# A change to a kernel

A Trainium2 kernel in raw Bass. Each change is traced through the code before it is run; then its result is given, and at the end why.

## The inputs

From the reference program:

~~~python
D_MODEL = 1024
BATCH = 1
SEQ = 512
DEPTH = 2
D_FF = 2816
MLSTM_HEADS = 4
MLSTM_HEAD_DIM = 64
MLSTM_WIDTH = MLSTM_HEADS * MLSTM_HEAD_DIM
MLSTM_CHUNK = 64
SSM_HEADS = 8
SSM_HEAD_DIM = 64
SSM_WIDTH = SSM_HEADS * SSM_HEAD_DIM
SSM_STATE = 128
SSM_GROUPS = 2
SSM_CONV = 4
SSM_CONV_DIM = SSM_WIDTH + 2 * SSM_GROUPS * SSM_STATE
SSM_CHUNK = 128
DIFF_HEADS = 4
DIFF_QK_DIM = 32
DIFF_V_DIM = 64
DIFF_WIDTH = DIFF_HEADS * DIFF_V_DIM
Q_BLOCK = 128
REL_BUCKETS = 32
REL_MAX_DIST = 128
D_MIX = MLSTM_WIDTH + SSM_WIDTH + DIFF_WIDTH
IN_SPLIT_SIZES = (MLSTM_WIDTH, MLSTM_WIDTH, MLSTM_WIDTH, MLSTM_WIDTH, MLSTM_HEADS, MLSTM_HEADS,
                  SSM_WIDTH, SSM_CONV_DIM, SSM_HEADS,
                  2 * DIFF_HEADS * DIFF_QK_DIM, 2 * DIFF_HEADS * DIFF_QK_DIM, DIFF_WIDTH)
D_IN = sum(IN_SPLIT_SIZES)
NORM_EPS = 1e-6
DEPTH_2 = 1
GRID_W = 64
CTX_LEN = 256
MIX_WIDTH = D_MODEL
DN_WIDTH = MIX_WIDTH // 2
DN_HEADS = 4
DN_HEAD_DIM = DN_WIDTH // DN_HEADS
def setup_inputs(seed=0):
    out = dict(first_inputs(seed))
    for name, value in second_inputs(seed + 1).items():
        if name != "x":
            out[name + "_2"] = value
    return out
def setup_inputs(seed=0):
    import zlib
    import numpy as np
    out = dict(_drawn_inputs(seed))
    spreads = {}
    factors = {'ssm_conv_b': 5.277,
     'ctx_2': 6.973,
     'c_ctx_2': 8.0,
     'b_mod_2': 8.0,
     'norm1_2': 8.0,
     'norm2_2': 8.0,
     'a_log_2': 3.73,
     'dn_norm_2': 8.0,
     'pool_scale_2': 4.297,
     'norm_f_2': 2.827}
    for name, (base, spread) in spreads.items():
        noise = np.random.default_rng([zlib.crc32(name.encode()), seed]).standard_normal(out[name].shape)
        drawn = base * np.exp(spread * noise) if base else spread * noise
        out[name] = __import__('jax').numpy.asarray(drawn.astype(out[name].dtype))
    for name, factor in factors.items():
        out[name] = (out[name] * factor).astype(out[name].dtype)
    return out
~~~

## The kernel

This version passes the check below. Parts that the changes do not touch are left out, as marked.

~~~python
import math
import numpy as np
import concourse.bass as bass
import concourse.mybir as mybir
from concourse.alu_op_type import AluOpType as ALU
F32 = mybir.dt.float32
FR = mybir.dt.float32r
U32 = mybir.dt.uint32
ACT = mybir.ActivationFunctionType
AX = mybir.AxisListType.X
T = 512
D = 1024
# ... lines 13 to 19 left out
SLOT = 2048
CONSTS = ["ident", "one", "b32", "GT", "LE", "LT", "GE", "NEGU", "I2"]
def const_arrays():
    p = np.arange(128)[:, None]
    j = np.arange(128)[None, :]
    c = {
        "ident": p == j, "one": np.ones((128, 128)), "b32": (p // 32 == j // 32) / 32.0,
        "GT": p > j, "LE": p <= j, "LT": p < j, "GE": p >= j,
        "NEGU": np.where(p <= j, 0.0, BIG), "I2": p % 64 == j % 64,
# ... lines 29 to 37 left out
    bucket = np.where(n < 16, n, np.minimum(large, 31))
    oh = ((bucket[None, :] == np.arange(32)[:, None]) & (rel >= 0)[None, :]).astype(np.float32)
    neg = np.tile(np.where(rel < 0, np.float32(-BIG), np.float32(0.0)), (128, 1))
    box = np.zeros((4, 512, 512), np.float32)
    for g, w in enumerate((2, 4, 8, 16)):
# ... lines 43 to 49 left out
        cnt = ((hr - lr)[:, None] * (hc - lc)[None, :]).astype(np.float64).reshape(512)
        K = np.kron(R, C) / cnt[:, None] - np.eye(512)
        box[g] = K.T
    box = box.reshape(4, 4, 128, 512).transpose(0, 2, 1, 3).reshape(4, 128, 2048)
    return k, sel.reshape(4, 512), oh, neg.astype(np.float32), np.ascontiguousarray(box)
# ... lines 55 to 61 left out
    out, at = {}, 0
# ... lines 63 to 66 left out
class Count:
    def __init__(self, nc, name, k):
        self.sem, self.n, self.value, self.k = nc.alloc_semaphore(name), 0, {}, k
    def tick(self, key, by=1):
        self.n += by
        assert self.value.setdefault(key, self.n) == self.n, key
        return self.sem, by
    def at(self, key):
        return self.sem, (self.value.get(key, 1) if self.k.counting else self.value[key])
class Part:
    def __init__(self, count, name):
        self.count, self.name = count, name
    def tick(self, key, by=1):
        return self.count.tick((self.name, key), by)
    def at(self, key):
        return self.count.at((self.name, key))
class Eng:
    def __init__(self, h):
        self.h, self.seen = h, {}
    def wait_ge(self, *points):
        for sem, v in points:
            if self.seen.get(sem.name, 0) < v:
                self.seen[sem.name] = v
                self.h.wait_ge(sem, v)
class Quiet:
    def __getattr__(self, name):
        return lambda *a, **kw: self
class Ring:
    def __init__(self, k, name, slots, before=None):
        self.slots, self.count, self.released = slots, 0, {}
        self.landed = [k.count(f"{name}{i}") for i in range(len(slots))]
        self.before = before or {}
    def reserve(self, m):
        self.count += m
        return self.count - m
    def place(self, n):
        return n % len(self.slots)
    def last(self, n):
        return n - len(self.slots)
    def free(self, e, n):
        i = self.place(n)
        if n >= len(self.slots):
            for c, key in self.released.get(self.last(n), ()):
                e.wait_ge(c.at(key))
        else:
            for c, key in self.before.get(i, ()):
                e.wait_ge(c.at(key))
    def load(self, e, n, src, w=SLOT):
        i = self.place(n)
        self.free(e, n)
        e.h.dma_start(self.slots[i][:, 0:w], src).then_inc(*self.landed[i].tick(n, 16))
    def at(self, n):
        return self.landed[self.place(n)].at(n)
# ... lines 120 to 128 stand in the diff
    def last(self, n):
        m = n - len(self.slots)
        return self.turns[m] if m < len(self.turns) else n - len(self.turns)
    def load(self, e, n, src):
        i, c = self.place(n), 0
        self.free(e, n)
        for part in self.slots[i]:
# ... lines 136 to 141 stand in the diff
                return part[:, c * 512:c * 512 + 512]
            c -= part.shape[1] // 512
def mm(e, out, l, r, start=True, stop=True):
    return e.h.matmul(out, l, r, start=start, stop=stop)
def mm3(e, out, l, r, start, stop):
    mm(e, out, l[0], r[0], start, False)
    mm(e, out, l[0], r[1], False, False)
    return mm(e, out, l[1], r[0], False, stop)
def tt(e, out, a, b, op):
    return e.h.tensor_tensor(out, a, b, op)
def ts(e, out, a, s1, op0, s2=None, op1=None):
    if op1 is None:
        return e.h.tensor_scalar(out, a, s1, None, op0)
    return e.h.tensor_scalar(out, a, s1, s2, op0, op1)
def stt(e, out, a, s, b, op0, op1):
    return e.h.scalar_tensor_tensor(out, a, s, b, op0, op1)
def act(e, out, a, f, bias=0.0, scale=1.0, acc=None):
    if acc is not None:
        return e.h.activation(out, a, f, bias=bias, scale=scale, accum_out=acc)
    return e.h.activation(out, a, f, bias=bias, scale=scale)
def v3(ap, a):
    return ap.rearrange("p (a b) -> p a b", a=a)
def v4(ap, a, b):
    return ap.rearrange("p (a b c) -> p a b c", a=a, b=b)
class Space:
    def __init__(self, *regions):
        self.regions, self.used = regions, [0] * len(regions)
    def get(self, n):
        n = (n + 7) // 8 * 8
        for i, r in enumerate(self.regions):
            if self.used[i] + n <= r.shape[1]:
                self.used[i] += n
                return r[:, self.used[i] - n:self.used[i]]
        raise MemoryError(n)
class Kernel:
    def __init__(self, nc, A, out_x):
        self.nc, self.A, self.out_x, self.counting = nc, A, out_x, True
        self.counts, self.top, self.where, self.nbuf, self.unit_log = {}, 0, {}, 0, []
        self.NM = 53000
        self.memu = nc.alloc_sbuf_tensor_at("memu", [128, 192], U32, offset=MEM_AT + 4 * self.NM)
        self.bank = [nc.alloc_psum_tensor(f"ps{i}", [128, 512], F32) for i in range(8)]
        al = self.al
        self.ring = Ring(self, "w_landed", [al(SLOT) for _ in range(NSLOT)])
        self.kst = al(128 * len(CONSTS))
        self.K = {n: self.kst[:, i * 128:(i + 1) * 128] for i, n in enumerate(CONSTS)}
        self.CO = {n: i * 128 for i, n in enumerate(CONSTS)}
        self.sel = al(512)
        self.coff, cn = offsets(COLS)
        self.roff, rn = offsets(ROWS)
        self.cols, self.oms = al(cn), al(16)
        self.rowsf = al(max(rn, SLOT))
        self.rows = self.rowsf[:, 0:rn]
        self.MOD = v3(al(96), 48)
        self.A1, self.A2, self.Ac = al(8), al(8), al(8)
        self.ms, self.warm = al(8), al(8)
        self.sw = v3(self.fr(al(1024)), 32)
        self.swh, self.swl = self.sw[:, :, 0:16], self.sw[:, :, 16:32]
        self.xT = v3(al(4096), 8)
        self.hTf = al(4096)
        self.hT = v3(self.hTf, 8)
        self.rstd = al(512)
        self.b4f = al(2048)
        self.bias4 = v3(self.b4f, 4)
        self.ctxS = v3(al(1024), 8)
        self.two = [al(512), al(512)]
        self.nacc = self.rstd
        self.low = al(4096)
        self.units = al(3 * 2048)
        self.base = self.top
        self.w_hi, self.w_lo, self.w_used = self.count("w_hi"), self.count("w_lo"), self.count("w_used")
        self.dram = nc.dram_tensor
        self.hd = nc.dram_tensor("h_scratch", [T, D], F32)
        self.idd = nc.dram_tensor("idx_scratch", [1024], U32)
        self.vd = nc.dram_tensor("val_scratch", [1024], F32)
        self.Fd = nc.dram_tensor("F_scratch", [4, 128, 640], F32)
# ... lines 217 to 220 left out
    def at(self, a, n, dt=F32):
        h = self.nc.alloc_sbuf_tensor_at(f"b{self.nbuf}", [128, n], dt, offset=MEM_AT + 4 * a)
        self.nbuf += 1
        self.where[h.name] = a
        return h[:, :]
    def al(self, n):
# ... lines 227 to 230 left out
        assert self.top <= self.NM, (self.top, self.NM)
        return self.at(a, n)
    def reset(self, to=None):
        self.top = self.base if to is None else to
    def fr(self, ap):
        return self.at(self.where[ap.tensor.name] + ap.offset, ap.shape[1], FR)
# ... lines 237 to 248 left out
class Stage:
    def __init__(self, k, kind, name):
        self.k, self.name = k, name
        self.P, self.S, self.V, self.G = (Part(k.count(f"{kind}_{n}"), name) for n in ("sums", "acts", "vecs", "pools"))
        self.ends = []
        self.two, self.nacc, self.rstd = k.two, k.nacc, k.rstd
        self.small_to = None
        self.lo = self.V
# ... lines 257 to 263 left out
class Item:
    def __init__(self, kind, n, half, src, tag, nf=8):
        self.kind, self.n, self.half, self.src, self.tag, self.nf = kind, n, half, src, tag, nf
class Dense(Stage):
    after, presplit = None, False
# ... lines 269 to 272 left out
    def add(self, kind, src, w, tag, nf=8):
        n = self.k.ring.reserve(1)
        for half in range(2):
# ... lines 276 to 290 left out
    def load_sp(self, e, i):
        it = self.items[i]
        if it.half == 0:
            self.k.ring.load(e, it.n, *it.src)
    def views(self, i):
        it, u = self.items[i], (self.g0 + i) % 3
        slot = self.k.ring.slot(it.n, it.src[1])
# ... lines 298 to 308 left out
    def split_act(self, e, i):
        hi, lo, src = self.views(i)
        e.wait_ge(self.k.ring.at(self.items[i].n))
# ... lines 312 to 317 left out
    def split_lo(self, e, i):
        hi, lo, src = self.views(i)
        e.wait_ge(self.S.at(("hi", i)))
        tt(e, lo, src, hi.bitcast(F32), ALU.subtract).then_inc(*self.lower(i).tick(("lo", i)))
        if self.items[i].half:
            self.k.ring.released[self.items[i].n] = [(self.lower(j), ("lo", j)) for j in (i - 1, i)]
# ... lines 324 to 329 left out
    def fm_pe(self, e, i, bank, n, src, ready, order=range(8)):
# ... lines 331 to 337 left out
    def tok_pe(self, e, i, bank, src, ready, tiles=(0, 1)):
        half = self.items[i].half
# ... lines 340 to 400 left out
    def scale_dve(self, e, n, src, dst, scale_col, shift_col=None, full=None, behind=()):
# ... lines 402 to 447 left out
class Begin(Dense):
    def __init__(self, k):
        super().__init__(k, "begin", "start")
        self.items = []
        self.dma = {n: k.count(f"in_{n}") for n in ("cols", "k_const")}
        self.dx = [k.count(f"in_x{i}") for i in range(4)]
        self.ends = [(self.V, ("add", 7))]
# ... lines 455 to 458 left out
    def act(self, e):
        k, A, after = self.k, self.k.A, self.after
        e.h.dma_start(k.cols, A["cols"]).then_inc(*self.dma["cols"].tick(0, 16))
        for i in range(4):
            e.h.dma_start(k.xT[:, 2 * i:2 * i + 2, :], v3(A["xt"], 8)[:, 2 * i:2 * i + 2, :]).then_inc(*self.dx[i].tick(0, 16))
        e.h.dma_start(k.kst, A["k_const"]).then_inc(*self.dma["k_const"].tick(0, 16))
# ... lines 465 to 467 left out
        e.wait_ge(self.dma["cols"].at(0))
# ... lines 469 to 475 left out
    def dve(self, e):
        k, after = self.k, self.after
        e.h.memset(k.warm, 1.0).then_inc(*self.V.tick("warm"))
        after.split_dve(e, 0)
        e.wait_ge(self.dma["cols"].at(0))
# ... lines 481 to 487 left out
class Modulation(Stage):
    def __init__(self, k, host):
        super().__init__(k, "mod", "mod")
        al, self.host = k.al, host
        self.oh, self.rb, self.neg = al(640), al(4), al(640)
        self.F = v3(al(2560), 4)
        self.smw, self.crow, self.tmp = al(512), al(2048), al(2048)
        self.load = {}
        self.dma = {n: k.count(f"in_{n}") for n in ("k_oh", "rel_bias", "k_neg", "smallw", "k_sel", "rows", "F_out", "bias", "crow")}
        self.ends = [(self.V, "Ac"), (self.dma["F_out"], 0)]
    def consts(self, e):
        e.wait_ge(self.host.before.dma["k_const"].at(0), self.dma["k_sel"].at(0), self.dma["rows"].at(0))
    def after_item(self, n):
        st = {5: [("begin", 0), ("small", 0)], 7: [("rel", 0)], 9: [("rel", 1), ("silu", 0)], 10: [("relout", 0)],
              72: [("MOD", 0)]}
        out = st.get(n, [])
        j, r = divmod(n - 11, 5)
        if 0 <= j < 12 and r < 4:
            if r % 2 == 0:
                self.load[2 * j + r // 2] = self.k.ring.reserve(1)
            out = out + [("mod", 4 * j + r)]
        return out
    def sp(self, e, name, i):
        k, A = self.k, self.k.A
        if name == "begin":
            for h in range(4):
                r = slice(32 * h, 32 * h + 32)
                e.h.dma_start(self.oh[r, :], A["k_oh"]).then_inc(*self.dma["k_oh"].tick(h - 3, 16))
                e.h.dma_start(self.rb[r, :], A["rel_bias"]).then_inc(*self.dma["rel_bias"].tick(h - 3, 16))
            e.h.dma_start(self.neg, A["k_neg"]).then_inc(*self.dma["k_neg"].tick(0, 16))
            e.h.dma_start(self.smw, A["smallw"]).then_inc(*self.dma["smallw"].tick(0, 16))
            e.h.dma_start(k.sel[0:4, :], A["k_sel"]).then_inc(*self.dma["k_sel"].tick(0, 16))
            e.h.dma_start(k.rows, A["rows"]).then_inc(*self.dma["rows"].tick(0, 16))
            e.h.dma_start(self.crow, A["crow"]).then_inc(*self.dma["crow"].tick(0, 16))
        elif name == "mod" and i % 2 == 0:
            self.k.ring.load(e, self.load[i // 2], self.k.A["wmod"][i // 2])
    def pe(self, e, name, i):
        k, B = self.k, self.k.bank
        if name == "rel":
            if i == 0:
                e.wait_ge(self.dma["k_oh"].at(0), self.dma["rel_bias"].at(0), self.host.S.at("rstd"))
# ... lines 529 to 537 left out
    def act(self, e, name, i):
        k, A = self.k, self.k.A
        if name == "small":
            e.wait_ge(self.dma["smallw"].at(0))
            e.h.copy(k.swh, v3(self.smw, 32)).then_inc(*self.S.tick("swh"))
        elif name == "silu":
            e.wait_ge(self.dma["crow"].at(0))
# ... lines 545 to 547 left out
    def dve(self, e, name, i):
# ... lines 549 to 558 left out
        elif name == "rel":
            c0, n = ((0, 512), (512, 128))[i]
            for h in range(4):
                e.wait_ge(self.P.at(("F", i, h)), self.dma["k_neg"].at(0))
# ... lines 563 to 567 left out
        elif name == "mod":
            n = self.load[i // 2]
            w = k.ring.slot(n)[:, 1024 * (i % 2):1024 * (i % 2) + 1024]
            e.wait_ge(k.ring.at(n), self.V.at("silu"))
# ... lines 572 to 577 left out
            if i % 2:
                k.ring.released[n] = [(self.V, ("mod", i, 1 if i < 16 else 0))]
# ... lines 580 to 589 left out
    def pool(self, e, name, i):
        k = self.k
        if name == "relout":
            e.wait_ge(self.V.at(("F", 1, 3)))
            e.h.dma_start(k.Fd.ap().rearrange("h p x -> p h x"), self.F).then_inc(*self.dma["F_out"].tick(0, 16))
            e.wait_ge(self.dma["F_out"].at(0))
            src = bass.AP(tensor=k.Fd, offset=127, ap=[[639, 128], [128 * 640, 4], [1, 512]])
            e.h.dma_start(k.bias4, src).then_inc(*self.dma["bias"].tick(0, 16))
# ... lines 598 to 664 left out
class Delta(Stage):
    SETUP = ("soft", "beta", "decay", "cum", "first")
    NAMES = ("ex", "kk", "tr", "lev0", "lev1", "lev2", "lev3", "lev4", "lev5", "Y", "off", "wu", "wS", "state")
    def __init__(self, k, name, nt, kT, Kt, Vt, qT, ab, O, groups, parts, al, host=None):
        super().__init__(k, "delta", name)
        self.ready, self.after = host is None, None
        self.nt, self.kT, self.Kt, self.Vt, self.qT, self.ab, self.O, self.host = nt, kT, Kt, Vt, qT, ab, O, host
        w8 = lambda: v3(k.al(8 * nt), nt)
        self.a, self.beta, self.x, self.e_, self.u, self.d = (w8() for _ in range(6))
        self.nb, self.eg, self.bg, self.tail, self.etot = (w8() for _ in range(5))
        self.m = m = len(groups[0])
        part = lambda a: [a[:, 128 * q:128 * q + 128] for q in range(m)]
        self.XB, self.kbg, self.vb, self.kt, self.P_, self.YT = (part(parts(128 * m)) for _ in range(6))
        self.nx = 128 if qT is None else 256
        self.Ex = [al(self.nx) for _ in range(m)]
        self.wT, self.uu = part(al(128 * m)), part(al(128 * m))
        self.W = part(al(128 * m)) if qT is not None else None
        self.LB = [al(192) for _ in range(m)]
        self.AI = [al(64) for _ in range(m // 2)]
        self.TT = part(al(128 * m))
        self.rounds = [(s, J) for J in groups for s in range(nt)]
        self.B = k.bank[8 - m:]
        self.last = "state" if qT is None else "out"
        s, J = self.rounds[-1]
        j = J[-1]
        self.ends = [(self.V, (s, j, self.last)), (self.P, (s, j, "state")), (self.S, (s, j, "wT")),
                     (self.G, (s, j, "kv" if self.ready else "mask"))]
# ... lines 692 to 699 left out
    def after_item(self, n):
        st = list(self.steps())
# ... lines 702 to 735 left out
    def pe_step(self, e, name, r):
        k, P, S, V, G, K = self.k, self.P, self.S, self.V, self.G, self.k.K
# ... lines 738 to 761 left out
        for j in J if name not in self.SETUP else ():
# ... lines 763 to 777 left out
            elif name == "kk":
                kh = self.kT[:, j % 4, self.cs(s, j)]
                e.wait_ge(S.at((s, j, "Ex")))
                p = mm(e, B[:, 0:128], kh, kh)
                if self.qT is not None:
                    p = mm(e, B[:, 128:256], kh, self.qT[:, j % 4, self.cs(s, j)])
# ... lines 784 to 842 left out
        P, S, V = self.P, self.S, self.V
# ... lines 844 to 862 left out
        k, P, S, V = self.k, self.P, self.S, self.V
# ... lines 864 to 929 left out
        k, P, S, V, G, K = self.k, self.P, self.S, self.V, self.G, self.k.K
# ... lines 931 to 1026 left out
        k, S, G = self.k, self.S, self.G
# ... lines 1028 to 1054 left out
class Context(Conv):
    def __init__(self, k, host):
        super().__init__(k, "ctx", "ctx")
        al, self.host = k.al, host
        self.kT, self.ab = v3(al(4 * 256), 4), v3(al(32), 2)
        hi = al(2048)
        self.Kt, self.Vt = v3(hi[:, 0:1024], 2), v3(hi[:, 1024:2048], 2)
        self.mark = k.top
        cT = al(2048)
        self.cT, self.hp = v3(cT, 8), k.parts(hi, cT, 256)
        self.two, self.rstd = [al(256), al(256)], al(256)
        self.nacc = self.rstd
        self.vT = v3(al(4 * 256), 4)
        self.conv_init(v3(al(2 * 260), 2), 256, [al(256) for _ in range(4)], 4,
                       lambda i: self.kT[:, i, :] if i < 4 else self.vT[:, i - 4, :], lambda i: 1.0 if i < 4 else None)
        self.at_item, self.n = [], None
        self.dma = k.count("in_ctx")
        self.ends = [(self.V, "S0"), (self.S, ("turn", 3)), (self.P, ("turn", 3))]
    def after_item(self, n):
        fixed = {1: [("load", 0)], 12: [("norm", 0)], 23: [("small", 0)], 24: [("small_tr", 0)],
# ... lines 1075 to 1091 left out
        src, dst = (self.kT, self.Kt) if m < 2 else (self.vT, self.Vt)
# ... lines 1093 to 1098 left out
        k, P, S, V, B = self.k, self.P, self.S, self.V, self.k.bank
# ... lines 1100 to 1125 left out
    def act(self, e, name, i):
        k, P, S, V, B = self.k, self.P, self.S, self.V, self.k.bank
        if name == "load":
            e.h.dma_start(self.cT, v3(k.A["ctxt"], 8)).then_inc(*self.dma.tick(0, 16))
        elif name == "stat":
            self.stat_act(e, i, self.cT[:, i, :], self.dma.at(0))
# ... lines 1132 to 1146 left out
        k, P, S, V, B = self.k, self.P, self.S, self.V, self.k.bank
# ... lines 1148 to 1175 left out
class FFN(Dense):
    def __init__(self, k, idx, nm, guest=None):
        super().__init__(k, "ffn", f"ffn{idx}")
        al = k.al
        k.reset()
        self.nm = nm
        self.hp = k.parts(k.hTf, k.low)
        self.ahi, self.alo = v3(k.fr(al(6 * 512)), 6), v3(k.fr(al(6 * 512)), 6)
        self.g = [al(512), al(512)]
        self.units()
        self.items, self.nt = [], 4
        self.shift = 2 if idx else 0
        self.f0 = [max(6 * grp - self.shift, 0) for grp in range(5)]
        self.mine, self.plan = [], {}
        self.guest = guest(k, self) if guest else None
        for grp in range(4):
            nf = min(self.f0[grp + 1], NF) - self.f0[grp]
            for f in range(self.f0[grp], self.f0[grp] + nf, 2):
                g, u = k.ring.reserve(1), k.ring.reserve(1)
                for h in range(2):
                    self.put(Item("fm", g, h, (k.A["wg"][idx, f // 2], SLOT), ("gate", f + h)))
                    self.put(Item("fm", u, h, (k.A["wu"][idx, f // 2], SLOT), ("up", f + h)))
            for d in range(0, 8, 2):
                n = k.ring.reserve(1)
                for h in range(2):
                    self.put(Item("down", n, h, (k.A[f"wd{idx}_{grp}"][d // 2], nf * 256), ("down", grp, d + h), nf))
        self.index = {it.tag: i for i, it in enumerate(self.items)}
        self.number()
        self.ends = [(self.V, ("add", 7)), (self.P, ("sum", self.mine[-1]))]
        if self.guest:
            self.ends = self.ends + self.guest.ends
    def put(self, item):
# ... lines 1208 to 1210 left out
        for name, j in self.guest.after_item(len(self.mine) - 1) if self.guest else ():
            if name == "item":
                if j % 2 == 0:
                    self.guest.n = self.k.ring.reserve(1)
                self.guest.at_item.append(len(self.items))
                self.items.append(Item("fm", self.guest.n, j % 2, (self.k.A["win2"][2 + j // 2], SLOT), ("item", j)))
# ... lines 1217 to 1234 left out
    def place(self, i):
        return self.mine.index(i)
    def bank(self, i):
        return self.k.bank[self.place(i) % 4]
    def read(self, i):
        tag = self.items[i].tag
        return self.V.at(tag if tag[0] == "down" else ({"gate": "g", "up": "both"}[tag[0]], tag[1]))
    def group(self, f):
        return min((f + self.shift) // 6, 3)
    def steps(self):
        yield from self.first()
        late = 3 if self.before.name == "start" else 1
        for i in range(len(self.items)):
# ... lines 1248 to 1256 left out
            for step in self.plan.get(i, ()):
# ... lines 1258 to 1268 left out
    def pe(self, e):
        k, P, S, V = self.k, self.P, self.S, self.V
        for name, i in self.steps():
            if name == "guest":
                self.guest.pe(e, *i)
            elif name == "norm":
                if self.before.name == "start":
                    e.wait_ge(self.before.dma["k_const"].at(0))
                self.norm_pe(e, k.bank[7], 512, self.before.V.at(("add", 7)))
            elif name == "sum":
# ... lines 1279 to 1283 left out
                n = self.place(i)
# ... lines 1285 to 1300 left out
    def act(self, e):
        k, P, S, V = self.k, self.P, self.S, self.V
        self.enter(e)
        for name, i in self.steps():
# ... lines 1305 to 1317 left out
            elif name == "read" and tag[0] == "up":
# ... lines 1319 to 1325 left out
                e.wait_ge(V.at(("both", f)))
# ... lines 1327 to 1335 left out
    def dve(self, e):
        k, P, S, V = self.k, self.P, self.S, self.V
        self.enter(e)
        for name, i in self.steps():
# ... lines 1340 to 1358 left out
            elif name == "read" and tag[0] == "up":
# ... lines 1360 to 1366 left out
                tt(e, t, t, self.bank(i)[:, :], ALU.mult).then_inc(*V.tick(("both", f)))
                e.wait_ge(S.at(("ahi", f)))
                tt(e, self.alo[:, fi, :], t, self.ahi[:, fi, :].bitcast(F32), ALU.subtract).then_inc(*V.tick(("alo", f)))
            elif name == "read":
# ... lines 1371 to 1374 left out
                if grp == 3:
                    for c in {0: (), 7: (6, 7)}.get(d, (d - 1,)):
# ... lines 1377 to 1380 left out
class Mixer(Dense):
    SSM = {8: (("A", 0),), 9: (("A", 1), ("B", 0)), 10: (("A", 2), ("B", 1), ("A", 3)), 11: (("B", 2), ("B", 3), ("A", 4)),
           12: (("A", 5), ("B", 4), ("A", 6)), 13: (("B", 5), ("A", 7), ("B", 6), ("B", 7))}
    WIDE = ((0, 512), (512, 896), (896, 1152), (1152, 1280))
    def __init__(self, k, l):
        super().__init__(k, "mix", f"mix{l}")
# ... lines 1387 to 1422 left out
        win = k.A["win"][l]
        for kind, name, first, n in (("fm", "xbc", 2, 4), ("fm", "qk", 0, 2), ("tok", "V1", 8, 1), ("fm", "dqk", 6, 2),
                                     ("tok", "dv", 12, 1), ("tok", "z", 10, 2), ("tok", "mo", 9, 1)):
            for i in range(n):
                self.add(kind, win[first + i], SLOT, (name, i))
        self.np = len(self.items)
        for blk in range(4):
            self.add("fm", k.A["wout"][l, blk], SLOT, ("out", blk))
# ... lines 1431 to 1467 left out
    def halved(self, i):
        return self.CUT.get(i - 1, 99) < len(list(self.behind(i - 1)))
# ... lines 1470 to 1492 left out
    def behind(self, i):
# ... lines 1494 to 1507 left out
        for which, h in self.SSM.get(i, ()):
# ... lines 1509 to 1528 left out
    def steps(self):
# ... lines 1530 to 1532 left out
        for i in range(self.np):
# ... lines 1534 to 1554 left out
            todo = list(self.behind(i))
            n = self.CUT.get(i, len(todo))
# ... lines 1557 to 1596 left out
        kind, blk, half = self.items[i].tag
# ... lines 1598 to 1624 left out
    def pe(self, e):
        k, P, S, V, G, K, B = self.k, self.P, self.S, self.V, self.G, self.k.K, self.k.bank
        for name, i in self.steps():
# ... lines 1628 to 1695 left out
            elif name == "mA":
                h, r0 = i, (i % 2) * 64
                qh, kh = self.qk[r0:r0 + 64, h // 2, :], self.qk[r0:r0 + 64, 2 + h // 2, :]
# ... lines 1699 to 1703 left out
                for s in range(4):
# ... lines 1705 to 1707 left out
                    mm(e, B[s][:, s0:512], kh[:, s0:s0 + 128], qh[:, s0:512]).then_inc(*P.tick(("qk", h, s)))
# ... lines 1709 to 1794 left out
        half = self.items[i].half
# ... lines 1796 to 1810 left out
        k, P, S, V, B = self.k, self.P, self.S, self.V, self.k.bank
# ... lines 1812 to 1844 left out
        P, S, V, B = self.P, self.S, self.V, self.k.bank
# ... lines 1846 to 1863 left out
        P, S, V, B = self.P, self.S, self.V, self.k.bank
# ... lines 1865 to 1884 left out
    def act(self, e):
        k, P, S, V, G, B = self.k, self.P, self.S, self.V, self.G, self.k.bank
        self.enter(e)
        for name, i in self.steps():
# ... lines 1889 to 2037 left out
            elif name == "parts":
                e.wait_ge(P.at(("turn", {0: 1, 6: 7}.get(i, i))))
# ... lines 2040 to 2059 left out
    def dve(self, e):
        k, P, S, V, K, B, G = self.k, self.P, self.S, self.V, self.k.K, self.k.bank, self.G
        self.enter(e)
        for name, i in self.steps():
# ... lines 2064 to 2077 left out
            elif name == "sum" and i < self.np:
# ... lines 2079 to 2084 left out
                for n in {4: (2,), 5: (3, 4), 6: (5,), 7: (6, 7)}.get(i, ()):
# ... lines 2086 to 2192 left out
        V, S, l = self.V, self.S, self.l
# ... lines 2194 to 2216 left out
        k, V, G, S = self.k, self.V, self.G, self.S
# ... lines 2218 to 2272 left out
        k, S, V = self.k, self.S, self.V
# ... lines 2274 to 2281 left out
        S, V = self.S, self.V
# ... lines 2283 to 2286 left out
        k, P, S, V, B = self.k, self.P, self.S, self.V, self.k.bank
# ... lines 2288 to 2305 left out
class Mixer2(Conv):
    def __init__(self, k):
        super().__init__(k, "mixb", "mixb")
        al = k.al
        k.reset()
        self.nt = 4
        self.qkf = al(4096)
        self.qT, self.kT = v3(self.qkf[:, 0:2048], 4), v3(self.qkf[:, 2048:4096], 4)
        self.gate, self.ab = v3(al(2048), 4), v3(al(64), 4)
        vTf, tmpf = al(2048), al(2048)
        self.vT = self.O = v3(vTf, 4)
        self.poolT = v3(tmpf, 4)
        self.utf, self.rawf = al(2048), al(2064)
        self.ut, self.mT, raw = v3(self.utf, 4), v3(self.rawf[:, 0:2048], 4), v3(self.rawf, 4)
        self.poolw = al(512)
        self.Kt, self.Vt = v3(k.low[:, 0:2048], 4), v3(k.low[:, 2048:4096], 4)
        self.units()
        self.hp = k.parts(k.hTf, k.low)
        self.conv_init(raw, 512, [tmpf[:, 512 * i:512 * i + 512] for i in range(4)], 0,
                       lambda i: (self.qT, self.kT, self.vT)[i // 4][:, i % 4, :],
                       lambda i: (128.0 ** -0.5, 1.0, None)[i // 4])
        self.dma = k.count("in_poolw")
        self.items = []
        w = k.A["win2"]
        for blk, kind in ((0, "fm"), (1, "fm"), (6, "gate"), (2, "fm"), (3, "fm"), (7, "gate"), (4, "fm"), (5, "fm"),
                          (8, "ut"), (9, "ut")):
            self.add("fm" if kind == "fm" else "tok", w[blk], SLOT, (kind, blk))
        self.number()
        self.last_gate = max(i for i, it in enumerate(self.items) if it.tag[0] == "gate")
        self.nbox = k.ring.reserve(4)
        self.ends = [(self.V, "O"), (self.S, ("mT", 3)), (self.P, ("pool", 3))]
    def sp(self, e):
        for i in range(len(self.items)):
            self.load_sp(e, i)
        for g in range(4):
            self.k.ring.load(e, self.nbox + g, self.k.A["k_box"][g])
# ... lines 2342 to 2394 left out
        kind, blk, half = self.items[i].tag
# ... lines 2396 to 2399 left out
        src, dst = (self.kT, self.Kt) if m < 4 else (self.vT, self.Vt)
        return [src[:, i, t * 128:t * 128 + 128] for i in range(4)], dst[:, t, :]
    def pe(self, e):
        k, P, S, V, B = self.k, self.P, self.S, self.V, self.k.bank
        self.enter(e)
        for name, i in self.steps():
# ... lines 2406 to 2448 left out
            elif name == "box":
                n = self.nbox + i
                bx = v3(k.ring.slot(n), 4)
                a = 2 * (i % 2)
                e.wait_ge(k.ring.at(n))
# ... lines 2454 to 2460 left out
                k.ring.released[n] = [(P, ("box", i))] + (self.delta.ends if i >= 2 else [])
            elif name == "pool":
                b = 2 * (i % 2) + 1
                e.wait_ge(S.at(("mT", i)), self.dma.at(0))
# ... lines 2465 to 2479 left out
    def act(self, e):
        k, P, S, V, B = self.k, self.P, self.S, self.V, self.k.bank
        self.enter(e)
        e.h.dma_start(self.poolw, k.A["poolw"]).then_inc(*self.dma.tick(0, 16))
# ... lines 2484 to 2520 left out
        k, P, S, V, B = self.k, self.P, self.S, self.V, self.k.bank
# ... lines 2522 to 2571 left out
class MixerOut(Dense):
    def __init__(self, k, m, delta):
        super().__init__(k, "outb", "outb")
        self.m, self.nt, self.delta = m, 4, delta
        self.ms = k.oms
        at = k.where[m.O.tensor.name]
        self.xw = v3(k.at(at, 4096), 8)
        w = [k.ctxS.rearrange("p a b -> p (a b)")[:, 128 * i:128 * i + 128] for i in range(3)]
        self.wr, self.wrn, self.wrs = (v3(a, 8) for a in w)
        self.wsum, self.base = (k.ctxS[:, 3, 16 * i:16 * i + 16] for i in range(2))
        self.dma = k.count("in_router")
        tail = k.at(k.where[k.sw.tensor.name], 1024)
        cut = lambda a: [k.fr(a[:, 512 * i:512 * i + 512]) for i in range(a.shape[1] // 512)]
        self.ohi = cut(k.hTf[:, 1024:3072]) + cut(m.qkf[:, 2048:4096])
        self.olo = cut(m.qkf[:, 0:2048]) + cut(k.hTf[:, 0:1024]) + cut(tail)
        self.units()
        self.items = []
        for blk in range(4):
            self.add("fm", k.A["wout2"][0, blk], SLOT, ("out", blk))
        self.number()
        self.ends = [(self.V, ("add", 7)), (self.P, ("sum", 7))]
# ... lines 2593 to 2605 left out
    def during(self, r, name):
        if r < 3:
            return {"ex": [("gate", 0)] if r == 0 else [], "wu": [("hi", r)], "wS": [("lo", r)]}.get(name, [])
        return {"kk": [("square", 1)], "tr": [("square", 2)], "lev0": [("root", 1)], "lev5": [("scale", 1), ("pool", 0)],
                "Y": [("pool", 1)], "off": [("scale", 2)], "wu": [("pool", 2), ("pool", 3)]}.get(name, [])
# ... lines 2611 to 2677 left out
        k, P, S, V, B = self.k, self.P, self.S, self.V, self.k.bank
# ... lines 2679 to 2704 left out
    def act(self, e):
        k, P, S, V, B = self.k, self.P, self.S, self.V, self.k.bank
# ... lines 2707 to 2711 left out
        e.h.dma_start(self.wr, v3(k.A["smallw"][:, 384:512], 8)).then_inc(*self.dma.tick(0, 16))
# ... lines 2713 to 2724 left out
    def dve(self, e):
        k, P, S, V, B = self.k, self.P, self.S, self.V, self.k.bank
# ... lines 2727 to 2733 left out
        for i in range(8):
# ... lines 2735 to 2740 left out
            if i == 0:
                e.wait_ge(self.dma.at(0))
# ... lines 2743 to 2751 left out
class Experts(Dense):
    def __init__(self, k, m):
        super().__init__(k, "exp", "exp")
        al = k.al
        at = k.where[k.units.tensor.name]
        htf = k.at(at, 4096)
        self.ht, self.out = v3(htf, 4), v3(htf, 4)
        k.reset(at + 4096)
        self.lg, self.mx = v3(al(64), 4), v3(al(4), 4)
        self.ex = [al(512), al(512)]
        self.wk = [x[0:32, 0:256] for x in self.ex]
        self.vals, self.vT, self.ixf, self.idxf, self.iot = al(64), al(8), al(8), al(64), al(512)
        self.later, self.first_won, self.far, self.best = al(8)[:, 0:1], al(8), al(16), al(8)
        self.rev, self.ms = al(128), al(16)
        assert k.top <= at + 6144
        k.reset(k.where[m.qkf.tensor.name])
        self.xe, self.xeT = al(1024), v3(al(1024), 8)
        later_a = al(2048)
        assert k.top <= k.where[m.gate.tensor.name]
        k.reset(k.where[m.gate.tensor.name])
        yef = al(2048)
        self.yhi, self.ylo = k.fr(yef[:, 0:1024]), k.fr(yef[:, 1024:2048])
        assert k.top <= k.where[m.O.tensor.name]
        k.reset(k.where[m.O.tensor.name])
        self.hid, self.hidT = al(1024), v3(al(1024), 8)
        later_b = al(2048)
        assert k.top <= k.where[m.utf.tensor.name]
        self.oh = [k.fr(x) for x in k.two]
        self.xt = [self.xe, later_a[:, 0:1024], later_b[:, 0:1024], later_b[:, 1024:2048]]
        self.rows = [later_a[:, 1024:1536], later_a[:, 1536:2048], k.two[0], self.iot]
        half = lambda a: [a[:, 0:SLOT], a[:, SLOT:2 * SLOT]]
        span = lambda a, n, skip=0: k.at(k.where[a.tensor.name] + skip, n)
        worn = span(m.poolw, SLOT)
        tables, states = span(k.kst, 1536, 256), span(k.ctxS, 1024)
        self.slots = [[a] for a in (k.b4f, *half(k.low), m.utf, m.rawf[:, 0:SLOT], worn)] + [[tables, states[:, 512:1024]]] + [
            [a] for a in (k.rowsf[:, 0:SLOT], yef, *k.ring.slots, *half(k.hTf), later_a, later_b, *half(htf))] + [
            [span(k.sw, 1024), k.rstd, states[:, 0:512]]]
# ... lines 2789 to 2795 stand in the diff
    def sp(self, e):
        k = self.k
        for i in range(7):
            self.ring.before[i] = self.delta.ends
        self.ring.before[7] = [(self.before.G, ("gate", 3))]
        self.ring.before[8] = [(self.before.V, ("normed", 15))]
        for i in range(4):
            old = [n for n in range(k.ring.count - 4, k.ring.count) if n % 4 == i][0]
            self.ring.before[9 + i] = k.ring.released.get(old, ())
        self.ring.before[13] = self.ring.before[14] = self.ring.before[15] = [(self.before.P, ("sum", 7))]
        self.ring.before[16] = [(self.P, ("ht", 7))]
        self.ring.before[17] = self.ring.before[18] = self.ring.before[19] = [(self.gat[0], 0)]
# ... lines 2808 to 2820 stand in the diff
        for c in self.stored:
            e.wait_ge(c.at(0))
        yield
    def wide_pe(self, e, pr, m, bank, src, halves=(0, 1)):
        for kh in halves:
            n = 24 * pr + 4 * m + 2 * kh
            e.wait_ge(self.ring.at(n), self.ring.at(n + 1))
            for c in range(4):
                kk = kh * 4 + c
                for x in range(2):
                    p = mm(e, bank[64 * x:64 * x + 64, :], src[:, kk, 64 * x:64 * x + 64], self.ring.chunk(n + x, c), kk == 0, kk == 7)
            p.then_inc(*self.P.tick(("w", pr, m, kh)))
            for x in range(2):
                self.ring.released[n + x] = [(self.P, ("w", pr, m, kh))]
    def tr_pe(self, e, name, pr, h, src):
        for c in range(4):
            kk = 4 * h + c
            p = self.k.tr(e, self.k.bank[6 + h][:, c * 128:c * 128 + 128], src[:, kk * 128:kk * 128 + 128])
        p.then_inc(*self.P.tick((name, pr, h)))
    def xT_pe(self, e, pr):
        e.wait_ge(self.gat[pr].at(0))
        for h in range(2):
            if pr:
                e.wait_ge((self.S if h else self.V).at(("hidT", pr - 1, h)))
            self.tr_pe(e, "xT", pr, h, self.xe)
    def y_pe(self, e, pr):
        P, V = self.P, self.V
        for c in range(8):
            e.wait_ge(V.at(("ye", pr, 1)), V.at(("oh", pr)))
            if c >= 4:
                e.wait_ge(V.at(("y", pr, c - 4)))
            elif c >= 2:
                e.wait_ge(V.at(("xT", pr + 1, c - 2)))
            b, f = self.k.bank[4 + c % 4], slice(c * 128, c * 128 + 128)
# ... lines 2855 to 2875 left out
        S, V = self.S, self.V
# ... lines 2877 to 2888 left out
    def pe(self, e):
        k, P, S, V, B = self.k, self.P, self.S, self.V, self.k.bank
# ... lines 2891 to 2902 left out
        for src, rev, b, name in ((self.vals, self.rev[:, 64:128], 0, "vT"), (self.idxf, self.rev[:, 0:64], 2, "ixT")):
            e.wait_ge(S.at(("ht", 3)), V.at("idxf" if b else "rev"))
# ... lines 2905 to 2911 left out
        for pr in range(8):
# ... lines 2913 to 2947 left out
    def ht_pe(self, e, m):
        i, k0, x = m // 2, 4 * (m % 2), self.before
        if m >= 6:
            e.wait_ge(self.S.at(("ht", m - 6)))
# ... lines 2952 to 2956 left out
        p.then_inc(*self.P.tick(("ht", m)))
    def act(self, e):
        k, P, S, V, B = self.k, self.P, self.S, self.V, self.k.bank
# ... lines 2960 to 2965 left out
        for m in range(8):
            i, k0 = m // 2, 4 * (m % 2)
            e.wait_ge(P.at(("ht", m)), S.at("rstd"))
            act(e, self.ht[:, i, k0 * 128:k0 * 128 + 512], self.htbank(m)[:, :], ACT.Copy, scale=k.ms[:, i:i + 1]).then_inc(
                *S.tick(("ht", m)))
        for pr in range(8):
# ... lines 2972 to 3032 left out
        P, S, V, B = self.P, self.S, self.V, self.k.bank
# ... lines 3034 to 3077 left out
        k, P, S, V, B, lg, mx = self.k, self.P, self.S, self.V, self.k.bank, self.lg, self.mx
# ... lines 3079 to 3134 left out
        for pr in range(8):
# ... lines 3136 to 3157 left out
    def pool(self, e):
# ... lines 3159 to 3166 left out
        e.wait_ge(self.dma["h"].at(3), V.at("ixT"))
        for pr in range(8):
            if pr:
                e.wait_ge(P.at(("xT", pr - 1, 1)))
            e.h.indirect_dma_start(self.xe, None, k.hd.ap(),
# ... lines 3172 to 3174 left out
def build(nc, A, out_x):
    k = Kernel(nc, A, out_x)
# ... lines 3177 to 3183 left out
    for s in stages:
        if s.name[:3] == "mix":
            s.bias_in = first.guest.dma["bias"]
    stages[2].raw_free = [(first.guest.dma["F_out"], 0)]
    stages[5].raw_free = stages[4].guest.ends
    m = Mixer2(k)
    n = k.ring.count
    space = Space(m.utf, m.rawf, *(k.ring.slots[i % 4] for i in (n + 2, n + 3)))
    stages += [m, Delta(k, "mixd", 4, m.kT, m.Kt, m.Vt, m.qT, m.ab, m.O, [(4, 5, 6, 7, 0, 1, 2, 3)], Space(k.hTf, k.b4f).get, space.get)]
    d = m.delta = stages[-1]
    d.after = MixerOut(k, m, d)
# ... lines 3195 to 3197 left out
        b.before = a
# ... lines 3199 to 3230 left out
        c.n = 0
    k.counting = False
    with nc.Block() as block:
        block.sync(sync)
        block.scalar(scalar)
        block.vector(vector)
        block.gpsimd(gpsimd)
        block.tensor(tensor)
def lay_out(i):
    f = lambda a: np.asarray(a)
    o = {}
    def blocks(w, nk, nc_):
        K_, N = w.shape
        a = w.reshape(K_ // (128 * nk), nk, 128, N // nc_, nc_).transpose(3, 0, 2, 1, 4)
        return a.reshape(-1, 128, nk * nc_)
    pairs = [("ffn1", 0), ("ffn2", 0), ("ffn1", 1), ("ffn2", 1)]
    o["wg"] = np.stack([blocks(f(i[n + "_w_gate"])[l], 8, 256) for n, l in pairs])
    o["wu"] = np.stack([blocks(f(i[n + "_w_up"])[l], 8, 256) for n, l in pairs])
    two = lambda a: a.reshape(4, 2, 128, -1).transpose(0, 2, 1, 3).reshape(4, 128, -1)
    for j, (n, l) in enumerate(pairs):
        cut = [0, 768, 1536, 2304, FF] if j == 0 else [0, 512, 1280, 2048, FF]
        for g in range(4):
            rows_ = f(i[n + "_w_down"])[l, cut[g]:cut[g + 1]]
            o[f"wd{j}_{g}"] = two(blocks(rows_, rows_.shape[0] // 128, 128))
    w = f(i["w_in"])
    fm = np.concatenate([w[:, :, 0:512], w[:, :, 1544:2568], w[:, :, 2576:3088], w[:, :, 512:1024],
                         w[:, :, 1032:1544], w[:, :, 3088:3344]], 2)
    o["win"] = np.stack([blocks(fm[l], 8, 256) for l in range(2)])
    o["wout"] = np.stack([blocks(f(i["w_out"])[l], 8, 256) for l in range(2)])
    w2 = f(i["w_in_2"])[0]
    o["win2"] = blocks(np.concatenate([w2[:, 0:1536], w2[:, 1552:2576]], 1), 8, 256)
    o["wout2"] = blocks(f(i["w_out_2"])[0], 8, 256)[None]
    o["wmod"] = f(i["w_mod_2"])[0].T.reshape(24, 2, 128, 1024).transpose(0, 2, 1, 3).reshape(24, 128, 2048)
# ... lines 3264 to 3270 stand in the diff
    o["poolw"] = f(i["pool_w_2"])[0].transpose(1, 0, 2).reshape(128, 512)
    c8 = lambda a: a.reshape(-1, 128).T
    cols, rows = {}, {}
    for l in range(2):
        cols[f"n1_{l}"] = c8(f(i["ffn1_norm_w"])[l])
        cols[f"nm_{l}"] = c8(f(i["mix_norm_w"])[l])
        cols[f"n2_{l}"] = c8(f(i["ffn2_norm_w"])[l])
        cols[f"cw_{l}"] = f(i["ssm_conv_w"])[l].reshape(4, 8, 128).transpose(2, 1, 0).reshape(128, 32)
        cols[f"cb_{l}"] = c8(f(i["ssm_conv_b"])[l])
        cols[f"qw_{l}"] = np.tile(f(i["diff_q_norm_w"])[l].reshape(64), 2)[:, None]
        cols[f"kw_{l}"] = np.tile(f(i["diff_k_norm_w"])[l].reshape(64), 2)[:, None]
        gb = np.concatenate([f(i["mlstm_gate_bias"])[l].reshape(8), f(i["ssm_dt_bias"])[l]])
        rows[f"gb_{l}"] = np.tile(gb, 4)
        rows[f"al_{l}"] = np.tile(f(i["ssm_A_log"])[l], 4)
        rows[f"D_{l}"] = f(i["ssm_D"])[l]
        yw = [f(i["mlstm_norm_w"])[l], f(i["ssm_norm_w"])[l], np.tile(f(i["diff_subln_w"])[l], 4)]
        cols[f"yw_{l}"] = c8(np.concatenate(yw))
        rows[f"lam_{l}"] = f(i["diff_lambda"])[l].reshape(128)
    cols["norm1"] = c8(f(i["norm1_2"])[0])
    cols["norm2"] = c8(f(i["norm2_2"])[0])
    cols["normf"] = c8(f(i["norm_f_2"]))
    cols["cw2"] = f(i["conv_w_2"])[0].reshape(4, 12, 128).transpose(2, 1, 0).reshape(128, 48)
    cols["psc"] = c8(f(i["pool_scale_2"])[0])
    cols["bmod"] = c8(f(i["b_mod_2"])[0])
    rows["al2"] = f(i["a_log_2"])[0].reshape(8)
    rows["dtb2"] = f(i["dt_bias_2"])[0].reshape(8)
    rows["dn"] = f(i["dn_norm_2"])[0]
    o["cols"] = np.concatenate([cols[n] for n, _ in COLS], 1)
    o["rows"] = np.tile(np.concatenate([rows[n] for n, _ in ROWS])[None], (128, 1))
    o["rel_bias"] = f(i["rel_bias"])
    o["xt"] = k8(f(i["x"])[0].T)
    o["ctxt"] = k8(f(i["ctx_2"])[0].T)
    o["k_const"], o["k_sel"], o["k_oh"], o["k_neg"], o["k_box"] = const_arrays()
    return {n: np.ascontiguousarray(a) for n, a in o.items()}
def kernel(**inputs):
# ... lines 3306 to 3309 left out
    A = {n[3:]: nc.dram_tensor(n, a.shape, mybir.dt.from_np(a.dtype), kind="ExternalInput").ap()
         for n, a in arrays.items()}
    out = nc.dram_tensor("out_x", (T, D), F32, kind="ExternalOutput").ap()
    build(nc, A, out)
    r = _run(nc, [arrays], core_ids=[0])
    return r.results[0]["out_x"].reshape(1, T, D)
~~~

## The check

Each version is built for the chip and then run in the instruction-level simulator with its race detector on. The run must end, and the outputs must be finite and agree with the reference within bounds. A version can fail by a data race, a semaphore race, a deadlock, NaN or inf, wrong values, a read of memory that it has not written, or a refusal by the build. The simulator fills memory that was never written with NaN and refuses most reads of bytes that still belong to an earlier tile.

## Change 1, to the kernel above

~~~diff
--- before.py
+++ after.py
@@ -120,9 +120,16 @@
     def slot(self, n, w=SLOT):
         return self.slots[self.place(n)][:, 0:w]
 class Once(Ring):
-    def __init__(self, k, name, slots, once):
+    def __init__(self, k, name, slots, once, pairs):
         super().__init__(k, name, slots)
-        self.turns = [i for i in range(len(slots)) if i not in once]
+        self.both = {}
+        self.wide = {a: k.at(k.where[slots[a][0].tensor.name] + slots[a][0].offset, 2 * SLOT) for a, b in pairs if self.joined(k, a, b)}
+        self.turns = [i for p in pairs for i in p]
+        assert sorted(self.turns + list(once)) == list(range(len(slots)))
+    def joined(self, k, a, b):
+        a, b = self.slots[a], self.slots[b]
+        at = [k.where[x[0].tensor.name] + x[0].offset for x in (a, b)]
+        return len(a) == len(b) == 1 and at[0] + SLOT == at[1]
     def place(self, n):
         m = n - len(self.slots)
         return n if m < 0 else self.turns[m % len(self.turns)]
@@ -136,6 +143,19 @@
             w = part.shape[1]
             e.h.dma_start(part, src[:, c:c + w]).then_inc(*self.landed[i].tick(n if c + w == SLOT else (n, c), 16))
             c += w
+    def load_two(self, e, n, src):
+        i = self.place(n)
+        if n >= len(self.slots) and i in self.wide:
+            self.free(e, n)
+            self.free(e, n + 1)
+            e.h.dma_start(self.wide[i], src).then_inc(*self.landed[i].tick(n, 16))
+            self.both[n + 1] = n
+        else:
+            self.load(e, n, src[:, 0:SLOT])
+            self.load(e, n + 1, src[:, SLOT:2 * SLOT])
+    def at(self, n):
+        n = self.both.get(n, n)
+        return self.landed[self.place(n)].at(n)
     def chunk(self, n, c):
         for part in self.slots[self.place(n)]:
             if c * 512 < part.shape[1]:
@@ -2789,7 +2809,9 @@
         self.idx, self.ixT = k.memu[:, 0:64], k.memu[:, 64:72]
         self.dma = {n: k.count(f"d_{n}") for n in ("h",)}
         self.gat = [k.count(f"gather{i}") for i in range(8)]
-        self.ring = Once(k, "e_landed", self.slots, (8, 15, 16))
+        self.ring = Once(k, "e_landed", self.slots, (8, 15, 16, 19),
+                         ((0, 5), (1, 2), (3, 4), (6, 7), (9, 10), (11, 12), (13, 14), (17, 18)))
+        assert sorted(self.ring.wide) == [1, 3, 9, 11, 13, 17]
         self.stored = [k.count(f"out_x{i}") for i in range(4)]
     def wides(self):
         return [("eg", 0), ("eu", 0), ("eg", 1), ("eu", 1), ("ed", 0), ("ed", 1)]
@@ -2808,13 +2830,12 @@
         for pr in range(8):
             for m, (w, half) in enumerate(self.wides()):
                 for kh in range(2):
-                    for x in range(2):
-                        if (pr, m, kh, x) == (0, 4, 0, 0):
-                            for i in range(4):
-                                e.wait_ge(self.S.at(("ht", 2 * i + 1)))
-                                e.h.dma_start(k.hd.ap()[i * 128:i * 128 + 128, :], self.ht[:, i, :]).then_inc(
-                                    *self.dma["h"].tick(i, 16))
-                        self.ring.load(e, 24 * pr + 4 * m + 2 * kh + x, k.A[w][(2 * pr + x) * 4 + half * 2 + kh])
+                    if (pr, m, kh) == (0, 4, 0):
+                        for i in range(4):
+                            e.wait_ge(self.S.at(("ht", 2 * i + 1)))
+                            e.h.dma_start(k.hd.ap()[i * 128:i * 128 + 128, :], self.ht[:, i, :]).then_inc(
+                                *self.dma["h"].tick(i, 16))
+                    self.ring.load_two(e, 24 * pr + 4 * m + 2 * kh, k.A[w][4 * pr + 2 * half + kh])
         for i in range(4):
             e.wait_ge(self.S.at(("out", i)), self.V.at(("out", i)))
             e.h.dma_start(k.out_x[i * 128:(i + 1) * 128, :], self.out[:, i, :]).then_inc(*self.stored[i].tick(0, 16))
@@ -3264,7 +3285,7 @@
     o["crow"] = np.tile(np.concatenate([f(i["c_2"])[0].reshape(-1), f(i["c_ctx_2"]).reshape(-1)])[None], (128, 1))
     for n, k in (("eg", "w_gate_2"), ("eu", "w_up_2"), ("ed", "w_down_2")):
         w = f(i[k])[0]
-        o[n] = w.reshape(16, 2, 4, 128, 2, 512).transpose(0, 4, 1, 3, 2, 5).reshape(64, 128, 2048)
+        o[n] = w.reshape(8, 2, 2, 4, 128, 2, 512).transpose(0, 5, 2, 4, 1, 3, 6).reshape(32, 128, 4096)
     k8 = lambda a: a.reshape(8, 128, -1).transpose(1, 0, 2).reshape(128, -1)
     sm = [np.concatenate([w_[:, 1024:1032], w_[:, 2568:2576]], 1) for w_ in f(i["w_in"])]
     o["smallw"] = np.concatenate([k8(sm[0]), k8(sm[1]), k8(w2[:, 1536:1552]), k8(f(i["w_router_2"])[0])], 1)
~~~

### Trace

1. The diff, in order.
- `Once.__init__` gains `pairs`, builds `both` and `wide`, and takes `turns` from the pairs. `wide` holds SBUF aliases of 4096 floats.
- `joined` compares the addresses of two slots.
- `load_two` moves two items with one DMA, and ticks only `landed[i]` of the first slot. `Once.at` redirects the second item.
- `Experts` makes slot 19 single-use, sets the pair list and asserts the wide keys.
- `sp` loads per `(pr, m, kh)` and keeps the four h stores at `(0, 4, 0)`.
- `lay_out` packs `eg`, `eu` and `ed` as 32 blocks of 128 by 4096.

2. Slot list. Index 0 is b4f, 1 and 2 are low, 3 is utf, 4 is rawf, 5 is worn, 6 is [tables, states], 7 is rowsf and 8 is yef. Indices 9 to 12 are the ring slots, 13 and 14 hTf, 15 later_a, 16 later_b, 17 and 18 htf, and 19 is the three-part slot. The eight pairs name 16 indices and `once` names 8, 15, 16, 19, so the first assert sees 0 to 19 exactly.

3. Does the second assert hold? Low, hTf and htf are halves of single 4096 buffers with offsets 0 and 2048, so 1, 13 and 17 join. `self.utf, self.rawf = al(2048), al(2064)` are consecutive, so 3 joins. The ring slots are successive `al(SLOT)` calls, so 9 and 11 join. Pair (6, 7) fails on `len(a)`, which is 2. For (0, 5), b4f is followed by ctxS, while worn starts at poolw, above `base`. The keys are [1, 3, 9, 11, 13, 17]. The body of `al` is left out, but 2048 is a multiple of any likely rounding. The alias at 3 takes utf's 2048 and the first 2048 of rawf's 2064; the others fit exactly. No alias spills.

4. Does `place` keep pairs together? Turns are [0, 5, 1, 2, 3, 4, 6, 7, 9, 10, 11, 12, 13, 14, 17, 18]. `n = 24 * pr + 4 * m + 2 * kh` is even, and so is n - 20, so n always takes the first member. n=20 and 21 give slots 0 and 5. n=22 and 23 give 1 and 2. n=34 and 35 give 17 and 18. n=36 wraps to slot 0. The last pair, 190 and 191, has m=170 and 171, residues 10 and 11, slots 11 and 12, which is a wide pair. It holds.

5. Does `last` name the previous tenant? n=21 gives turns[1]=5, whose tenant is item 5. n=22 and 23 give items 1 and 2. From n=36 on it is n-16: 36 gives 20, and 190 gives 174, with (174-20)%16=10, slot 11 again. `len(self.turns)` is now 16, and both branches agree with `place`.

6. Can a wide DMA overwrite a tile still being read? For n=22 it calls `free` for 22 and for 23. These wait on `("w", 0, 0, 0)` for item 1 and `("w", 0, 0, 1)` for item 2. `wide_pe` sets `released[n + x]` for both x, on the group's last matmul. The Trainium skill's TensorE page says matmuls complete in program order, so this tick covers every earlier matmul of the group. The earlier DMAs into the bytes are covered too, because that group first waited for both landings. Nothing unordered remains.

7. Does the reader wait for the right count? Item 1 gives `landed[1]` the value 16, and item 22 gives 32. `both[23] = 22`, so `at(23)` returns `landed[1]` at 32. `landed[2]` stays at 16 after item 2 and is not asked for again. The DMA page of the Trainium skill says that only the full increment of 16 means all data landed; the wait asks for all of it. Could item 22's early increments satisfy the wait for item 1 at 16? The load issues only after PE passed that wait and finished the group. No race there.

8. Counting pass against real pass. `value` and `released` persist, and so does `both`. If PE is counted before SP, `at(23)` looks at its own slot and gets the default 1 through `value.get(key,1)`. In the emitted pass `both` is already full, so no KeyError arises from key 23. The ticks repeat in the same order, so the `setdefault` assert in `tick` is satisfied.

9. Non-wide pairs. (0, 5) and (6, 7) go through `self.load` with `src[:, 0:SLOT]` and the upper half. Slot 6 still issues parts of 1536 and 512; its item key takes the total after both, so a wait needs both DMAs. Items 0 to 19 all take this branch, since `n >= len(self.slots)` is false, so the `before` guards stay in use for each.

10. Does SP's order create a cycle? The h stores come before item 16, as before: m=4 and kh=0 make n=16. Item 17 then waits for gather 0, which needs those stores, already issued. Items 20 and 21 need groups of items 0 and 5; 34 and 35 need 17 and 18. In the steady state 36 and 37 need 20 and 21. Every wait points at items issued earlier, and the largest backward reach needed by a pair never includes the pair itself. One slot fewer only makes the prefetch shallower. No cycle shows.

11. Are the weight bytes right? New axes are (pr, x, kh, c, p, half, col). The transpose (0,5,2,4,1,3,6) gives (pr, half, kh, p, x, c, col). Block index 4 pr + 2 half + kh matches the load; free position is 2048 x + 512 c + col. `chunk(n + 1, c)` reads the second slot, the upper half of the alias, so x=1 comes out. At pr=7, half=1, kh=1 the index is 31, the last of 32. In the old array x=0 was block (2pr)*4 + 2half + kh, the same expert. The values agree.

12. Is the new operand legal? It is a 128-partition fp32 SBUF destination with 16 KiB contiguous per partition, and an HBM source of the same shape. Dimension 0 alone steps partitions. The row stays below the 64 KiB of which the DMA page warns, and the descriptor count is far under its limit.

13. Slot reuse at the end. `self.out` lies over slots 17 and 18. Their last tenants are now n=178 and 179, in group (7, 2, 1), before the down projections of pair 7. Under 17 turns index 14 was last used by n=187. The out writes stand in left-out lines, but these tenants finish earlier than before. Slot 19 (sw, rstd, states) is also quiet after item 19. The printed single-use tiles yef, later_a and later_b keep their item numbers 8, 15 and 16.

14. Forecast. No fault is found. The riskiest access is the wide DMA over two tiles with a single semaphore. Overwriting is closed by the two `free` calls, and reading by `n = self.both.get(n, n)`. What remains is scratch use in unprinted final lines, which might rely on the old last slots. A pass is expected.

Verdict before the run: it passes the check (chance of passing: 88 in 100).

### Result

The version read memory that it had not written, or went out of bounds.

~~~text
RuntimeError: Attempt to read data for sbuf tensor b24_74 (id: 31) accessed memory that's potentially conflicting with
  - b352_402 (line 242, 
~~~

## Trying a fix

The message refuses a read through `b24_74` of bytes that conflict with `b352_402`; it is cut inside the entry for the latter. Line 242 there is the `alloc_sbuf_tensor_at` line of `at`. Counting the printed calls of `at` in `Kernel.__init__` from the four ring slots as b0 to b3 makes b24 `self.low`; b352 is likely `wide[1]`. Slots 1 and 2 are halves of `low`. From item 22 on, `load_two` writes them through `self.wide[i]`, the line that sets the fault off, while `chunk` still returns slices of `self.slots`. The bytes then belong to the alias, so the matmul's read by the old tensor is refused, however well it is ordered. A repair has to read items moved together through the tensor that wrote them. `chunk` is the one place that serves all six wide pairs, both members of each.

~~~diff
--- before.py
+++ after.py
@@ -158,4 +158,9 @@
         return self.landed[self.place(n)].at(n)
     def chunk(self, n, c):
+        x = n % 2
+        i = self.place(n - x)
+        if n - x >= len(self.slots) and i in self.wide:
+            at = x * SLOT + c * 512
+            return self.wide[i][:, at:at + 512]
         for part in self.slots[self.place(n)]:
             if c * 512 < part.shape[1]:
~~~

Pairs start at even items, so `n - x` names the first and selects the same alias as `load_two`. Items below 20 and the narrow pairs keep their old tensors, matching their writes. Both halves keep their addresses and type, and no semaphore count or space total changes. The remaining risk is a left-out reader that bypasses `chunk`, or final output lines that relied on the old turns of slots 17, 18 and 19. A pass is likely. Chance of passing: 87 in 100.

The patched version passed the check.

The run confirms that reading paired items through `self.wide` cures the fault for the check, and that the feared left-out readers and final output lines broke nothing there; the patched version was not run on a chip. Addresses, waits and the wide DMAs stay the same, and nothing is given up. The patch changes only the tensor name through which the matmuls read, so it quiets the check and leaves the work on a chip as it was. The count to b24 takes it that `al`, partly left out, calls `at` once. `Once.__init__` could instead make each wide pair's slots slices of its alias (not run).

## Why change 1 failed

The deciding rule comes from the check's text and the message: most reads, this matmul's among them, are refused while their bytes belong to another tensor's write, and the simulator judges this by tensor, so equal addresses do not satisfy it. Before the change, `load` wrote and `chunk` read the same `self.slots` entries, which kept these lines safe.

On a chip. Only the checker objects to this; by the code and the pages no harm to the result on a chip follows (not run).

The trace in hindsight. Step 11 went wrong. It said `chunk(n + 1, c)` "reads the second slot, the upper half of the alias", and treated equal addresses as enough, without comparing the name that wrote the bytes with the name that read them. The printed code showed the mismatch: `e.h.dma_start(self.wide[i], src)` against `for part in self.slots[self.place(n)]`. Step 14 repeated the gap by closing the riskiest access with `n = self.both.get(n, n)`, which settles timing only.

Steps 6 and 7, on overwriting and on the landing count, hold in the patched version, as do the turns of steps 4 and 5. They concern order and place, which the fault did not touch.

To carry over. When a change reads or writes through an overlapping `alloc_sbuf_tensor_at` view, check that each read of those bytes uses the tensor that last wrote them, because this simulator tracks ownership by tensor and correct addresses with correct waits do not suffice.
